# A change to a kernel

A Trainium2 kernel in raw Bass. Each change is traced through the code before it is run; then its result is given, and at the end why.

## The inputs

From the reference program:

~~~python
D_MODEL = 1024
BATCH = 1
SEQ = 512
DEPTH = 2
DEC_BATCH = 8
DEC_SEQ = 1
PAST_LEN = 1024
PAGE_SIZE = 128
N_EVEN = (DEPTH + 1) // 2
N_ODD = DEPTH // 2
FOX_HEADS = 8
FOX_HEAD_DIM = 64
FOX_DIM = FOX_HEADS * FOX_HEAD_DIM
Q_BLOCK = 128
CONV_CH = D_MODEL // 2
CONV_GROUPS = 8
CONV_WIDTH = 31
RET_HEADS = 4
RET_KEY_DIM = D_MODEL // RET_HEADS
RET_VAL_DIM = 2 * D_MODEL // RET_HEADS
RET_CHUNK = 128
FFN_HIDDEN = -(-8 * D_MODEL // (3 * 256)) * 256
EVEN_IN = 3 * FOX_DIM + FOX_HEADS + 2 * CONV_CH
ODD_IN = 2 * RET_HEADS * RET_KEY_DIM + 2 * RET_HEADS * RET_VAL_DIM
EPS = 1e-6
ROPE_BASE = 10000.0
kernel_name = 'fox_conformer_retnet_adaln_step'
~~~

The reference program's inputs, by name, type and shape:

~~~text
x_prompt: float32 [1, 512, 1024]
x_sample: float32 [8, 1, 1024]
cache_k: float32 [1, 80, 128, 8, 64]
cache_v: float32 [1, 80, 128, 8, 64]
cache_logf: float32 [1, 80, 128, 8]
state_conv: float32 [1, 8, 30, 512]
state_ret: float32 [1, 8, 4, 256, 512]
page_table: int32 [8, 8]
c_prompt: float32 [1, 1024]
c_sample: float32 [8, 1024]
ada_w: float32 [2, 1024, 6144]
ada_b: float32 [2, 6144]
norm_mix_g: float32 [2, 1024]
norm_ffn_g: float32 [2, 1024]
w_in_even: float32 [1, 1024, 2568]
b_forget: float32 [1, 8]
conv_w: float32 [1, 31, 512]
conv_b: float32 [1, 512]
conv_norm_g: float32 [1, 512]
conv_norm_b: float32 [1, 512]
w_out_even: float32 [1, 1024, 1024]
w_in_odd: float32 [1, 1024, 6144]
ret_norm_g: float32 [1, 2048]
w_out_odd: float32 [1, 2048, 1024]
w_ffn_gate: float32 [2, 1024, 2816]
w_ffn_up: float32 [2, 1024, 2816]
w_ffn_down: float32 [2, 2816, 1024]
final_norm_g: float32 [1024]
~~~

## The kernel

This version passes the check below. Parts that the changes do not touch are left out, as marked.

~~~python
import math
from contextlib import ExitStack
import concourse.bass as bass
import concourse.mybir as mybir
import numpy as np
P = 128
D = 1024
KD = D // P
L = 512
TB = L // P
NB = 8
T = NB + L
CH = T // 2
HEADS = 8
# ... lines 15 to 19 left out
RH = 4
# ... lines 21 to 33 left out
C_KDEC = C_SIN + T
C_END = C_KDEC + TB * RH
N_IN_EVEN = 0
N_OUT_EVEN = 20
N_FFN = (28, 160)
N_ODD = 96
N_BLOCKS = 228
HEAD_BLOCKS = 12
# ... lines 42 to 54 stand in the diff
    at, out = N_FFN[layer], []
    for _, tiles in THIRDS:
# ... lines 57 to 59 left out
def head_start(h):
    return N_ODD + HEAD_BLOCKS * h + (KD if h == RH - 1 else 0)
# ... lines 62 to 69 left out
def out_start(pair):
    return head_start(2 + pair) + HEAD_BLOCKS
def k_tiles(n):
    for layer in range(2):
        down = ffn_starts(layer)[2][1]
# ... lines 75 to 80 left out
V_CW = V_ADAB + N_ADA
V_END = V_CW + CW * 4
def psum_jobs():
    jobs = [(("xT", k), "D") for k in range(KD)] + [("xs", "D")]
    jobs += [("cT", "D"), ("vec", "D"), (("sc", 0), "D"), (("sc", 1), "D")]
    def norm(i):
        return [(("ss", i, 0), "D"), (("ss", i, 1), "D")]
    jobs += norm(0) + [(("ada", g), "D") for g in range(ADA_FIRST)] + [(("flT", c), "A") for c in range(2)] + [("fl", "D")]
# ... lines 89 to 91 left out
    jobs += [(("ada", g), "D") for g in range(ADA_FIRST, ADA_ATT)]
# ... lines 93 to 97 left out
    for h in range(HEADS):
        if h + 1 < HEADS:
            jobs += [(("ckb", h + 1), "A")]
        for q in range(TB):
            jobs += [(("pt", h, q), "A")]
            if h + 1 < HEADS:
                jobs += [(("s", h + 1, q), "D")]
# ... lines 105 to 113 stand in the diff
    for h in range(RH + 1):
        for q in range(HEAD_BLOCKS):
# ... lines 116 to 120 left out
                jobs += [(("so", h - 1, b), "D")]
            if h > 0 and q == 0:
# ... lines 123 to 128 stand in the diff
            jobs += [(("rkn", h, tb), "A") for tb in range(TB)]
        if h < RH:
            jobs += [(("ra", h, j), "D") for j in range(TB)]
# ... lines 132 to 146 left out
        jobs = psum_jobs()
# ... lines 148 to 165 left out
    def up(self, instruction, sem):
        instruction.then_inc(sem, 1)
        self.count[sem.name] = self.count.get(sem.name, 0) + 1
    def skip(self, sem, n):
        self.count[sem.name] = self.count.get(sem.name, 0) + n
    def own(self, sem, back=0):
# ... lines 172 to 174 left out
def build(nc, A):
# ... lines 176 to 178 left out
    jobs = Jobs()
    at = [(nc.sbuf_base + 63) // 64 * 64]
    def sb(name, shape, dtype=f32):
        t = nc.alloc_sbuf_tensor_at(name, shape, dtype, offset=at[0])
        at[0] += (math.prod(shape[1:]) * 4 + 31) // 32 * 32
        assert at[0] <= nc.sbuf_usable_end, (name, at[0])
        return t
# ... lines 186 to 188 left out
    mod = sb("mod", [P, N_ADA, 9])
    coef = sb("coef", [P, KD, 9])
    raw = sb("raw", [P, 4, KD, P])
# ... lines 192 to 197 left out
    cT = sb("cT", [P, KD, 9])
# ... lines 199 to 202 left out
    h_at = at[0]
# ... lines 204 to 217 left out
    at[0] = h_at
# ... lines 219 to 223 left out
    at[0] = scratch_end
# ... lines 225 to 236 left out
    at[0] = scratch_end
# ... lines 238 to 241 left out
    at[0] = scaled_at
    flt = sb("flt", [HEADS, T])
    at[0] = vt_at
# ... lines 245 to 247 left out
    at[0] = vt_at
    AT = sb("AT", [P, 4, T])
    at[0] = g_at
    CV = sb("CV", [P, 4, T])
    at[0] = gl_at
    CR = sb("CR", [8, T])
    back = sb("back", [8, 4 * P])
    at[0] = h_at
# ... lines 256 to 259 left out
    at[0] = h_at + NB * 512 * 4
    sq4 = sb("sq4", [P, 4, T])
    at[0] = free_at
# ... lines 263 to 266 left out
    at[0] = free_at
# ... lines 268 to 270 left out
    at[0] = h_at + NB * 512 * 4
    vp = sb("vp", [P, 8, 512])
    at[0] = gate_at
    rows_early = sb("rows_early", [9, 2, 512])
    at[0] = vt_at
    rows_late = sb("rows_late", [9, 2, 512])
    at[0] = scratch_end
    spare = sb("spare", [P, 8, KD, P])
    rows_norm = sb("rows_norm", [9, 2, 512])
    at[0] = h_at
    vm = sb("vm", [HEADS, 2, 512])
    at[0] = up_at
# ... lines 283 to 286 left out
    at[0] = us_at
    qsn = sb("qsn", [NB, 512])
    cum8 = sb("cum8", [HEADS, L])
    at[0] = even_end
# ... lines 291 to 296 left out
    at[0] = ko_at
    lg = sb("lg", [NPG, P * HEADS])
    vts = sb("vts", [P, 4, NB])
    at[0] = free_at
    dec = sb("dec", [P, L])
# ... lines 302 to 318 left out
    stat = sb("stat", [NB, 2])
    at[0] = raw_at
# ... lines 321 to 326 stand in the diff
    RSQ = sb("RSQ", [P, 4, T])
    at[0] = g_at
# ... lines 329 to 332 left out
    with ctx:
        def sem(name):
            return ctx.enter_context(nc.semaphore(name))
        Gp = [ctx.enter_context(nc.psum_tensor(f"product{i}", [P, 2, 512], f32)) for i in range(2)]
        Jp = [ctx.enter_context(nc.psum_tensor(f"job{i}", [P, 512], f32)) for i in range(4)]
        ident_loaded, xn_loaded = sem("ident_loaded"), [sem(f"xn_loaded{i}") for i in range(2)]
        x_loaded, rows_loaded, pages_loaded = sem("x_loaded"), sem("rows_loaded"), sem("pages_loaded")
# ... lines 340 to 346 stand in the diff
        stage_stored = [sem(f"stage_stored{i}") for i in range(2)]
        out_done, v_stored = sem("out_done"), sem("v_stored")
        block_done, ada_used, job_done = sem("block_done"), sem("ada_used"), sem("job_done")
        ada_taken = sem("ada_taken")
        sq_used, v_used, st_used = sem("sq_used"), sem("v_used"), sem("st_used")
        vm_used = sem("vm_used")
        slot_act, slot_dve = sem("slot_act"), sem("slot_dve")
        emptied = {"A": sem("emptied_act"), "D": sem("emptied_dve")}
# ... lines 355 to 388 left out
        def wait_job(eng, name):
            eng.wait_ge(job_done, jobs.done(name))
        def wait_emptied(eng, name):
            e, n = jobs.emptied(name)
            eng.wait_ge(emptied[e], n)
# ... lines 394 to 396 left out
        runs, ra, rd = {}, 2, 1
        for name, a, d in (
            [("in_even", 20, 0), ("out_even", 0, KD)]
            + [x for t, (_, n) in enumerate(THIRDS) for x in ((("gu", 0, t), n, n), (("dn", 0, t), 0, KD))]
            + [(("head", h), HEAD_BLOCKS, 0) for h in range(3)] + [(("out", 0), 0, KD), (("head", 3), HEAD_BLOCKS, 0), (("out", 1), 0, KD)]
            + [x for t, (_, n) in enumerate(THIRDS) for x in ((("gu", 1, t), n, n), (("dn", 1, t), 0, KD))]
        ):
            runs[name] = (ra, rd)
            ra, rd = ra + a, rd + d
        N_ROW_LOADS, G_FFN = 13, (5, 47)
        X_BEFORE = (0, 0, 24, 40, 64)
        L_OF = (0, 0, 1, 1)
        def raw_count(n, ada=False):
            if ada:
                before = 0 if n < 4 * ADA_FIRST else N_OUT_EVEN
            else:
# ... lines 413 to 418 stand in the diff
        def st_load(h, b):
# ... lines 420 to 428 left out
        def mod_at(layer, part):
            return layer * 48 + part * KD
        block = ctx.enter_context(nc.Block())
        @block.tensor
        def _(pe):
# ... lines 434 to 455 left out
            bank = open_job("cT")
# ... lines 457 to 463 left out
            turn(bank[:, V_ADAB:V_ADAB + N_ADA], rows_a[:], N_ADA)
# ... lines 465 to 470 left out
            def norm(i):
# ... lines 472 to 481 left out
                for g in ada_norm_groups(i):
                    bank = open_job(("adr", g))
                    for j in range(4):
                        b = 4 * (g % 2) + j
                        pe.wait_ge(spare_loaded, 16 * (8 * i - 8 + b + 1))
                        for k in range(KD):
                            mm = pe.matmul(bank[0:9, j * P:(j + 1) * P], cT[:, k, :], spare[:, b, k, :],
                                           start=k == 0, stop=k == KD - 1)
                    close(mm)
            def norm_turns(i):
                for g in ada_norm_groups(i):
                    ada_turn(g)
            norm(0)
            def ada_block(m):
                g, j = m // 4, m % 4
                if j == 0 and g >= 2:
                    pe.wait_ge(ada_taken, g - 1)
                pe.wait_ge(raw_loaded[j], raw_count(m, ada=True))
                for k in range(KD):
                    mm = pe.matmul(Gp[g % 2][0:9, 0, j * P:(j + 1) * P], cT[:, k, :], raw[:, j, k, :],
                                   start=k == 0, stop=k == KD - 1)
                mm.then_inc(ada_used, 1)
            def ada_turn(g):
# ... lines 505 to 512 stand in the diff
            def ada_groups(first, end, begun=0):
                for g in range(first, end):
                    for j in range(4 if g >= first + begun else 0):
                        ada_block(4 * g + j)
                    if g > first:
                        ada_turn(g - 1)
                ada_turn(end - 1)
            wait_emptied(pe, "cT")
            ada_groups(0, ADA_FIRST)
            def product(j, slot, kt, hi, lo):
                for c in range(2):
                    cols = slice(c * CH, (c + 1) * CH)
                    for k in range(kt):
                        for p, (w, x) in enumerate(((w_lo, hi), (w_hi, lo), (w_hi, hi))):
                            mm = pe.matmul(Gp[slot][:, c, 0:CH], w[:, j, k, :], x[:, k, cols],
                                           start=k == 0 and p == 0, stop=k == kt - 1 and p == 2)
                return mm
            def first_pair(ready, before, n0, kt, hi, lo, base_a, base_d):
                for k in range(kt):
                    pe.wait_ge(ready, before + k + 1)
                    for j in range(2):
# ... lines 534 to 536 left out
                        for c in range(2):
                            for p, (w, x) in enumerate(((w_lo, hi), (w_hi, lo), (w_hi, hi))):
                                mm = pe.matmul(Gp[j][:, c, 0:CH], w[:, j, k, :], x[:, k, c * CH:(c + 1) * CH],
                                               start=k == 0 and p == 0, stop=k == kt - 1 and p == 2)
                        if k == kt - 1:
                            mm.then_inc(block_done, 1)
            def slots_free(base_a, base_d):
                pe.wait_ge(slot_act, base_a)
                if base_d > 0:
                    pe.wait_ge(slot_dve, base_d)
            def run(name, n0, bodies, kt, hi, lo, engine, first=None, between=None):
                base_a, base_d = runs[name]
                if first is None:
                    slots_free(base_a, base_d - 1)
                def body(i, js=range(4)):
                    for j in js:
# ... lines 553 to 555 left out
                        elif engine == "gu":
                            s, base = (slot_act, base_a) if j % 2 == 0 else (slot_dve, base_d)
                            pe.wait_ge(s, base + 2 * i + j // 2)
                        elif engine == "A":
                            pe.wait_ge(slot_act, base_a + 4 * i + j - 1)
                        else:
                            pe.wait_ge(slot_dve, base_d + 4 * i + j - 1)
                        product(j, j % 2, kt, hi, lo).then_inc(block_done, 1)
                if first is not None:
                    first_pair(*first, n0, kt, hi, lo, base_a, base_d)
# ... lines 566 to 579 left out
            def forget_columns():
                wait_emptied(pe, ("flT", 1))
                bank = open_job("fl")
                for b in range(5):
                    c0 = 0 if b == 0 else NB + (b - 1) * P
# ... lines 585 to 588 left out
            pe.wait_ge(slot_act, runs["in_even"][0] + 20)
            pe.wait_ge(slot_act, runs["in_even"][0] + 20)
# ... lines 591 to 666 left out
            for h in range(HEADS):
                if h + 1 < HEADS:
                    cum_rows(h + 1)
                for q in range(TB):
# ... lines 671 to 678 left out
                    for m in range(ada_by(x - 1), ada_by(x)):
                        ada_block(m)
                    if ada_turned(x) is not None:
                        ada_turn(ada_turned(x))
                bank = open_job(("o", h))
                wait_emptied(pe, ("pt", h, TB - 1))
                rows = slice(HD * (h % 2), HD * (h % 2) + HD)
                for b in range(TB):
# ... lines 687 to 698 stand in the diff
                      start=True, stop=False)
            close(pe.matmul(bank[:, :], ones, EX[:].rearrange("p h b g -> p (h b g)"), start=False, stop=True))
# ... lines 701 to 704 left out
            for h in range(HEADS):
                c = C_B64 + HD * (h % 2)
# ... lines 707 to 715 stand in the diff
            bank = open_job("dn")
            pe.wait_ge(samp_dve, 6)
            close(pe.matmul(bank[:, 0:64], ones, small[:, 6, :], start=True, stop=True))
            pe.wait_ge(samp_dve, 7)
            turned = open_job("ov")
# ... lines 721 to 724 left out
                                   one_col[0:HEADS], start=True, stop=True)
                return mm
# ... lines 727 to 732 stand in the diff
                                   start=g == 0, stop=g == 7)
                    mm.then_inc(v_used, 1)
# ... lines 735 to 740 stand in the diff
            def ffn(layer, i):
                norm(i)
                for t, ((_, kt), (n0, n1)) in enumerate(zip(THIRDS, ffn_starts(layer))):
                    run(("gu", layer, t), n0, kt // 2, KD, H_hi, H_lo, "gu", first=(h_ready, KD * i) if t == 0 else None)
                    if t == 0:
                        norm_turns(i)
                    run(("dn", layer, t), n1, 2, kt, G_hi, G_lo, "D",
                        first=(g_ready, G_FFN[layer] + sum(x for _, x in THIRDS[:t])))
            ffn(0, 1)
            norm(2)
            def head_block(h, q):
                base_a, base_d = runs[("head", h)]
                if h == 0 and q < 2:
                    if q == 0:
                        first_pair(h_ready, KD * 2, head_start(0), KD, H_hi, H_lo, base_a, base_d)
# ... lines 756 to 758 left out
                n = head_start(h) + q
                pe.wait_ge(lo_ready, n + 1)
                if q >= 2:
                    pe.wait_ge(slot_act, base_a + q - 1)
                product(n % 4, n % 2, KD, H_hi, H_lo).then_inc(block_done, 1)
# ... lines 764 to 776 left out
            def query(h, b):
                bank = open_job(("so", h, b))
                pe.wait_ge(qs_ready, h + 1)
                pe.wait_ge(st_updated, h * NB + b + 1)
                for d in range(2):
# ... lines 782 to 787 stand in the diff
                        values_of(h - 1, state_at(h, q))
                    if h < RH:
# ... lines 790 to 795 left out
                        over_features("rm", h - 1, (0, 1))
                    elif h > 0 and q == 1:
# ... lines 798 to 803 stand in the diff
                    pe.wait_ge(slot_act, runs[("head", h)][0] + HEAD_BLOCKS)
                    for b in range(TB):
# ... lines 806 to 816 left out
                if h < RH:
                    for j in range(TB):
                        bank = open_job(("ra", h, j))
# ... lines 820 to 836 left out
                if h < RH:
                    wait_emptied(pe, ("ra", h, TB - 1))
# ... lines 839 to 866 left out
        def _(act):
            n = Tally(act)
            def f(out, in_, func, **kw):
                return nc.scalar.activation(out, in_, func, **kw)
# ... lines 871 to 908 left out
            def split_hi(j, m, kt):
                act.wait_ge(raw_loaded[j], raw_count(m) if isinstance(m, int) else m[0])
                if not isinstance(m, int):
                    act.wait_ge(block_done, m[1])
                elif m >= 4:
                    act.wait_ge(block_done, m - 3)
                f(w_hi[:, j, 0:kt, :], raw[:, j, 0:kt, :], ACT.Copy).then_inc(hi_ready, 1)
            def ahead(m):
                if m < N_BLOCKS:
                    split_hi(m % 4, m, k_tiles(m))
            def product_done(m):
                act.wait_ge(block_done, m + 1)
# ... lines 921 to 924 left out
            def take_rows(g):
                act.wait_ge(ada_used, 4 * g + 4)
                if g >= 2:
                    wait_job(act, ("ada", g - 2))
                n.up(f(ada_rows(g), Gp[g % 2][0:9, 0, :], ACT.Copy), ada_taken)
            def take_norm_rows(i):
                for g in ada_norm_groups(i):
                    wait_job(act, ("adr", g))
# ... lines 933 to 963 left out
            def stage_out(name, part, width, dst):
# ... lines 965 to 970 left out
                n.up(f(kn_out[0:part, s, 0:width], bank[0:part, 0:width], ACT.Copy), emptied["A"])
# ... lines 972 to 978 left out
            n.up(f(qsn[:], Jp[jobs.bank("qs")][0:NB, :], ACT.Copy), emptied["A"])
            for b in range(NB):
                wait_job(act, ("qb", b))
                n.up(f(QB[:, b, :], Jp[jobs.bank(("qb", b))][:, :], ACT.Copy, scale=FOX_SCALE), emptied["A"])
# ... lines 983 to 985 left out
            for g in range(ADA_FIRST, ADA_ATT):
                take_rows(g)
# ... lines 988 to 996 left out
            for t in range(4):
# ... lines 998 to 1003 left out
                n.up(f(G_hi[:, 4 + t, :], full[:, t % 2, :], ACT.Copy), ghi_ready)
            wait_job(act, "cumT")
            n.up(f(cum8[:], Jp[jobs.bank("cumT")][0:8, :], ACT.Copy), emptied["A"])
            for b in range(TB):
                stage_out(("kn", b), P, 512, A["k_prompt"][0, 0, b * P:(b + 1) * P].rearrange("p h d -> p (h d)"))
            for b in range(TB):
                wait_job(act, ("vn", b))
                n.up(f(VN[:, b, :], Jp[jobs.bank(("vn", b))][:, :], ACT.Copy), emptied["A"])
# ... lines 1012 to 1015 left out
            def row_of_sums(h):
# ... lines 1017 to 1019 left out
                n.up(f(ckb[:, h % 2, :], Jp[jobs.bank(("ckb", h))][:, :], ACT.Copy), emptied["A"])
            def exps(h, q):
                x = h * TB + q
# ... lines 1023 to 1028 stand in the diff
            for h in range(HEADS):
                if h + 1 < HEADS:
# ... lines 1031 to 1033 left out
                for q in range(TB):
                    wait_job(act, ("pt", h, q))
                    n.up(f(PTS[:, 0:q + 1, q * P:(q + 1) * P],
                           Jp[jobs.bank(("pt", h, q))][:, 0:(q + 1) * P].rearrange("p (b c) -> p b c", c=P),
                           ACT.Copy), emptied["A"])
                    if h + 1 < HEADS:
                        exps(h + 1, q)
                    x = h * TB + q
# ... lines 1042 to 1057 stand in the diff
            n.up(f(small[:, 2, :], Jp[jobs.bank("cl")][:, 0:64], ACT.Copy), emptied["A"])
            act.wait_ge(samp_dve, 5)
            n.up(f(small[:, 4, :], small[:, 4, :], ACT.Exp), samp_act)
            n.up(f(SC[:], SC[:], ACT.Exp), samp_act)
            def gates(layer):
                for t, ((_, kt), (n0, n1)) in enumerate(zip(THIRDS, ffn_starts(layer))):
                    base_a, base_d = runs[("gu", layer, t)]
                    g0 = G_FFN[layer] + sum(x for _, x in THIRDS[:t])
                    def body(i, n0=n0, base_d=base_d, g0=g0):
                        for j in range(4):
                            m = n0 + 4 * i + j + 2
                            jj = (j + 2) % 4
                            if isinstance(i, int):
                                ahead(m)
                            else:
                                split_hi(jj, (16 * (n0 // 4 + ADA_NORM + 1 + (j + 2) // 4) + 16 * i, m - 3), KD)
                            if j % 2 == 0:
                                act.wait_ge(block_done, n0 + 4 * i + j + 1)
                                act.wait_ge(slot_dve, base_d + 2 * i + j // 2 - 1)
                                f(halves(gate[:, j // 2, :]), slot(0), ACT.Silu).then_inc(slot_act, 1)
                            else:
                                act.wait_ge(slot_dve, base_d + 2 * i + j // 2 + 1)
                                f(G_hi[:, ds(2 * i + j // 2, 1), :].rearrange("p o n -> p (o n)"),
                                  full[:, j // 2, :], ACT.Copy).then_inc(ghi_ready, 1)
                    with act.Fori(0, kt // 2 - 1) as i:
                        body(i)
# ... lines 1084 to 1092 stand in the diff
            modulate(1)
            take_norm_rows(1)
# ... lines 1095 to 1099 left out
            def tail(h, q):
# ... lines 1101 to 1104 left out
                elif q == 3:
                    for e in range(4):
                        act.wait_ge(ret_gated, 4 * h + e + 1)
                        n.up(f(G_hi[:, 4 * (h % 2) + e, :], GS[:, e, :], ACT.Copy), ghi_ready)
# ... lines 1109 to 1111 left out
            def decay_state(h, b):
                act.wait_ge(st_loaded[st_slot(h, b)], 16 * st_load(h, b))
                n.up(f(state(h, b), state(h, b), ACT.Copy, scale=GAMMA[h]), st_scaled)
            for h in range(RH + 1):
                for q in range(HEAD_BLOCKS):
                    if h < RH:
                        m = head_start(h) + q
                        ahead(m + 2)
# ... lines 1120 to 1124 left out
                    if h < RH:
# ... lines 1126 to 1129 left out
                        if q < 2:
                            o = f(halves(QK[:, q, :]), src, ACT.Copy)
                        elif q < 4:
                            o = f(halves(QK[:, q, :]), src, ACT.Copy, scale=DK ** -0.5)
                        elif q < 8:
                            o = f(halves(RVT[:, q - 4, :]), src, ACT.Copy)
                        else:
                            o = f(halves(GS[:, q - 8, :]), src, ACT.Silu)
# ... lines 1138 to 1143 stand in the diff
                    for q in range(KD):
                        ahead(out_start(1) + q + 2)
                    break
                for b in range(TB):
                    wait_job(act, ("rvn", h, b))
                    n.up(f(RVN[:, b, :], Jp[jobs.bank(("rvn", h, b))][:, :], ACT.Copy), emptied["A"])
                wait_job(act, ("rvs", h))
                n.up(f(vsn[:], Jp[jobs.bank(("rvs", h))][0:NB, :], ACT.Copy), emptied["A"])
                for b in range(TB):
                    wait_job(act, ("rkn", h, b))
                    c0 = C_KDEC + b * RH + h
                    n.up(f(KDN[:, b, :], Jp[jobs.bank(("rkn", h, b))][:, 0:DK], ACT.Copy,
                           scale=con[:, c0:c0 + 1]), emptied["A"])
                if h > 0:
                    root_rows(h - 1)
                for d in range(2):
# ... lines 1160 to 1162 left out
                    n.up(f(so[:, d, :], Jp[jobs.bank(("rst", h, d))][:, :], ACT.Copy), emptied["A"])
# ... lines 1164 to 1166 left out
                for e in range(4):
# ... lines 1168 to 1170 left out
                    n.up(f(RVT[:, e, NB:T], Jp[jobs.bank(("ro", h, e))][:, :], ACT.Copy), emptied["A"])
                if h == 2:
                    for q in range(KD):
                        ahead(out_start(0) + q + 2)
# ... lines 1175 to 1179 left out
            for f in range(2):
                for b in range(TB + 1):
                    name = ("y", b, f) if b < TB else ("ys", f)
                    if jobs.emptied(name)[0] == "A":
                        part = P if b < TB else NB
                        wait_job(act, name)
                        n.up(nc.scalar.activation(yo[0:part, 5 * f + b, :], Jp[jobs.bank(name)][0:part, :], ACT.Copy),
                             emptied["A"])
        @block.vector
        def _(dve):
# ... lines 1190 to 1197 left out
            def lo(m, j=None, kt=KD):
                if isinstance(m, int):
                    if m >= N_BLOCKS:
                        return
                    j, kt = m % 4, k_tiles(m)
                dve.wait_ge(hi_ready, m + 1)
                v.tensor_tensor(w_lo[:, j, 0:kt, :], raw[:, j, 0:kt, :], w_hi[:, j, 0:kt, :].bitcast(f32),
                                ALU.subtract).then_inc(lo_ready, 1)
# ... lines 1206 to 1211 left out
            n.up(v.tensor_copy(X[:, :, 0:NB], bank[:, 0:KD * NB].rearrange("p (k b) -> p k b", b=NB)), emptied["D"])
            n.up(v.tensor_copy(cT[:].rearrange("p k b -> p (k b)"), bank_of("cT")[:, 0:KD * 9]), emptied["D"])
# ... lines 1214 to 1226 left out
            def modulate(i):
                layer, second = L_OF[i], i % 2
# ... lines 1229 to 1261 left out
            def update(m, n_block, part):
                g = part + m
                dve.wait_ge(block_done, n_block + 1)
# ... lines 1265 to 1275 left out
            def ada_mod(g):
                n.up(v.tensor_tensor(mod[:, 4 * g:4 * g + 4, :],
                                     bank_of(("ada", g))[:, 0:36].rearrange("p (m c) -> p m c", c=9),
                                     vec[:, V_ADAB + 4 * g:V_ADAB + 4 * g + 4].unsqueeze(2).broadcast_to((P, 4, 9)),
                                     ALU.add), emptied["D"])
# ... lines 1281 to 1304 left out
            for m in range(20):
                if m + 2 < N_OUT_EVEN:
                    lo(m + 2)
                if 4 <= m < 8:
                    t = m - 4
                    dve.wait_ge(slot_act, runs["in_even"][0] + m + 1)
# ... lines 1311 to 1336 left out
            for g in range(ADA_FIRST, ADA_ATT):
                ada_mod(g)
# ... lines 1339 to 1375 left out
            for h in range(HEADS):
                for q in range(TB):
# ... lines 1378 to 1382 left out
                    if ada_turned(x) is not None:
                        ada_mod(ada_turned(x))
                    dots(x)
                rows_ = slice(HD * (h % 2), HD * (h % 2) + HD)
# ... lines 1387 to 1395 stand in the diff
                step(v.tensor_tensor(EX[:, :, :, g], EX[:, :, :, g - 1], LT[:, :, :, g - 1], ALU.add))
# ... lines 1397 to 1411 left out
            n.up(v.tensor_reduce(small[0:64, 6, 0:1], bank_of("mt")[0:64, 0:P], AX.X, ALU.max), emptied["D"])
            n.own(emptied["D"])
            n.up(v.tensor_scalar(small[0:64, 7, :], ident[0:64, 0:64], small[0:64, 6, 0:1], None, ALU.mult), samp_dve)
            n.up(v.tensor_tensor(small[:, 5, :], bank_of("mb")[:, 0:64], small[:, 4, :], ALU.max), emptied["D"])
# ... lines 1416 to 1422 left out
            n.up(v.tensor_tensor(small[:, 0, :], bank_of("dn")[:, 0:64], small[:, 4, :], ALU.add), emptied["D"])
# ... lines 1424 to 1434 left out
            for b in range(NB):
# ... lines 1436 to 1438 left out
                n.up(v.tensor_tensor(vm[:, b % 2, :].rearrange("p (h d) -> p h d", d=HD),
                                     Gp[b // 2 % 2][0:HEADS, b % 2, :].rearrange("p (h d) -> p h d", d=HD),
                                     own_head, ALU.mult), vm_ready)
# ... lines 1442 to 1449 stand in the diff
            def ffn(layer, i):
                rstd_parts(i)
                modulate(i)
                ghi0 = 4 + 38 * layer
                for t, ((_, kt), (n0, n1)) in enumerate(zip(THIRDS, ffn_starts(layer))):
                    base_a, base_d = runs[("gu", layer, t)]
                    done = sum(x for _, x in THIRDS[:t])
                    def body(i, n0=n0, base_a=base_a, done=done):
                        for j in range(4):
                            m = n0 + 4 * i + j + 2
                            if isinstance(i, int):
                                lo(m)
                            else:
                                lo(m, (j + 2) % 4, KD)
                            if j % 2 == 0:
                                dve.wait_ge(block_done, n0 + 4 * i + j + 2)
                                dve.wait_ge(slot_act, base_a + 2 * i + j // 2 + 1)
                                dve.wait_ge(ghi_ready, ghi0 + done + 2 * i + j // 2 - 1)
                                dst, up = full[:, j // 2, :], gate[:, j // 2, :]
                                v.tensor_tensor(dst.rearrange("p (c n) -> p c n", c=2), up.rearrange("p (c n) -> p c n", c=2),
                                                Gp[1][:, :, 0:CH], ALU.mult).then_inc(slot_dve, 1)
# ... lines 1471 to 1478 left out
                    if t == 0:
                        for g in ada_norm_groups(i):
                            ada_mod(g)
                    n.skip(slot_dve, kt)
                    n.skip(g_ready, kt)
                    for q in range(KD):
                        lo(n1 + q + 2)
                        update(q, n1 + q, mod_at(layer, 5))
# ... lines 1487 to 1501 left out
            def tail(h, q):
# ... lines 1503 to 1526 left out
                elif q == 3:
# ... lines 1528 to 1542 left out
                    n.up(v.tensor_copy(osum[:], bank[0:NB, :]), emptied["D"])
                else:
                    n.own(emptied["D"])
                    n.up(v.tensor_tensor(osum[:], osum[:], bank[0:NB, :], ALU.add), emptied["D"])
# ... lines 1547 to 1573 left out
            for h in range(RH + 1):
                for q in range(HEAD_BLOCKS):
                    if h < RH:
                        lo(head_start(h) + q + 2)
# ... lines 1578 to 1582 left out
                        new_state(h - 1, state_at(h, q))
                    if h == RH:
# ... lines 1585 to 1590 stand in the diff
                if h == 0:
                    for g in ada_norm_groups(2):
                        ada_mod(g)
# ... lines 1594 to 1601 left out
                if h < RH:
                    dve.wait_ge(dec_loaded, 16 * (h + 1))
                    for j in range(TB):
                        w = L - j * P
                        n.up(v.tensor_tensor(AD[:, j, 0:w], bank_of(("ra", h, j))[:, 0:w], dec[:, 0:w], ALU.mult),
# ... lines 1607 to 1610 left out
                if h < RH:
                    n.own(g_ready)
                    dve.wait_ge(slot_act, runs[("head", h)][0] + HEAD_BLOCKS)
# ... lines 1614 to 1618 left out
                if h in (2, RH):
# ... lines 1620 to 1622 left out
                    for q in range(KD):
                        lo(n0 + q + 2)
# ... lines 1625 to 1634 left out
        def _(pool):
# ... lines 1636 to 1689 left out
            v.indirect_dma_start(lg[:], None, A["cache_logf"][0].rearrange("n p h -> n (p h)"),
                                 bass.IndirectOffsetOnAxis(pt_col[:, 0:1], 0)).then_inc(lg_loaded, 16)
# ... lines 1692 to 1698 stand in the diff
            for b in range(2):
                load_state(0, b)
            for h in range(RH):
                if h == RH - 1:
                    pool.wait_ge(qs_ready, RH)
                    wait_job(pool, ("ra", h, TB - 1))
# ... lines 1705 to 1713 left out
                for b in range(NB):
# ... lines 1715 to 1720 left out
                    elif b < 2:
# ... lines 1722 to 1731 left out
        def _(sp):
# ... lines 1733 to 1741 left out
            def columns(w, k0, kt, c0):
                return w[k0 * P:(k0 + kt) * P, ds(c0, P)].rearrange("(k p) m -> p k m", p=P)
            def load(j, src, kt=KD):
                sp.dma_start(raw[:, j, 0:kt, :], src).then_inc(raw_loaded[j], 16)
            def load_ada(m, layer, c0):
                load(m % 4, columns(A["ada_w"][layer], 0, KD, c0))
            for m in range(4 * ADA_FIRST):
                if m >= 4:
                    sp.wait_ge(ada_used, m - 3)
                load_ada(m, 0, m * P)
            def load_n(n, w, k0, c0, kt=KD):
                if n < 4:
                    sp.wait_ge(ada_used, 4 * ADA_FIRST + n - 3)
                elif N_OUT_EVEN <= n < N_OUT_EVEN + 4:
                    sp.wait_ge(ada_used, 4 * ADA_NORM + n - N_OUT_EVEN - 3)
                else:
                    sp.wait_ge(lo_ready, n - 3)
                load(n % 4, columns(w, k0, kt, c0), kt)
            w = A["w_in_even"][0]
            for n, c0 in enumerate([1544 + P * j for j in range(4)] + [2056 + P * j for j in range(4)]
                                   + [P * j for j in range(12)]):
                load_n(n, w, 0, c0)
# ... lines 1764 to 1770 stand in the diff
                else:
                    sp.wait_ge(ada_used, m - 3)
                load_ada(m, 0, m * P)
            for m in range(4 * ADA_ATT, 4 * ADA_ATT + 4):
                sp.wait_ge(ada_used, m - 3)
                load_ada(m, 0, m * P)
# ... lines 1777 to 1784 left out
            for j in range(4):
                load_n(N_OUT_EVEN + j, A["w_out_even"][0], 0, P * j)
# ... lines 1787 to 1790 left out
            load_spare(1)
            for j in range(4, 8):
                load_n(N_OUT_EVEN + j, A["w_out_even"][0], 0, P * j)
            def ffn(layer):
                wg, wu, wd = A["w_ffn_gate"][layer], A["w_ffn_up"][layer], A["w_ffn_down"][layer]
                for (k0, kt), (n0, n1) in zip(THIRDS, ffn_starts(layer)):
                    with sp.Fori(0, kt // 2) as i:
                        for j in range(4):
                            sp.wait_ge(lo_ready, n0 + 4 * i + j - 3)
                            load(j, columns(wu if j % 2 else wg, 0, KD, (k0 + j // 2) * P + 2 * P * i))
                    with sp.Fori(0, 2) as i:
                        for j in range(4):
                            sp.wait_ge(lo_ready, n1 + 4 * i + j - 3)
                            load(j, columns(wd, k0, kt, 4 * P * i + j * P), kt)
                    if layer == 0 and k0 == 0:
                        wait_job(sp, ("adr", ADA_NORM + 1))
                        load_spare(2)
            ffn(0)
            w = A["w_in_odd"][0]
            for h in range(RH):
                cols = ([h * DK + P * j for j in range(2)] + [D + h * DK + P * j for j in range(2)]
                        + [2 * D + h * DV + P * j for j in range(4)] + [4 * D + h * DV + P * j for j in range(4)])
                for j in range(HEAD_BLOCKS):
                    load_n(head_start(h) + j, w, 0, cols[j])
                if h >= 1:
                    wait_emptied(sp, ("ra", h - 1, TB - 1))
# ... lines 1817 to 1822 stand in the diff
                cols = slice(f * 512, (f + 1) * 512)
                for b in range(TB):
# ... lines 1825 to 1828 left out
            for s in {s.name: s for s in outs}.values():
                sp.wait_ge(s, 16 * sum(o.name == s.name for o in outs))
# ... lines 1831 to 1853 left out
_INS = ["x_prompt", "x_sample", "cache_k", "cache_v", "cache_logf", "state_conv", "state_ret", "page_table",
        "c_prompt", "c_sample", "ada_w", "ada_b", "norm_mix_g", "norm_ffn_g", "w_in_even", "b_forget",
# ... lines 1856 to 1876 left out
~~~

## The check

Each version is built for the chip and then run in the instruction-level simulator with its race detector on. The run must end, and the outputs must be finite and agree with the reference within bounds. A version can fail by a data race, a semaphore race, a deadlock, NaN or inf, wrong values, a read of memory that it has not written, or a refusal by the build. The simulator fills memory that was never written with NaN and refuses most reads of bytes that still belong to an earlier tile. The race detector takes semaphore waits and drains, with what follows from them, as order. Queue order serves between TensorE's matmuls and transposes, except in the row-tile case below; on another engine it does not order a compute instruction's write after an earlier compute instruction's read, whatever the distance. It also counts as data races, when nothing orders them, two engines on one PSUM bank and 32-partition quadrant, reads included; two matmuls from different row tiles of one tiling mode into one bank and quadrant; and two Pool instructions in which different Q7 cores both read or both write the same 16 partitions, the cores being counted from each operand's start partition. A wait on an engine's compute instruction covers its earlier compute instructions. Most reads of SBUF or PSUM bytes last written under another tensor's name are refused, padding included.

## Change 1, to the kernel above

~~~diff
--- before.py
+++ after.py
@@ -42,13 +42,16 @@
 N_ADA = 96
 ADA_FIRST = 4
 ADA_ATT = 8
-ADA_NORM = 20
+ADA_NORM = 18
+ADA_LATE = 22
 def ada_by(x):
-    return 4 * ADA_ATT + 3 * (x + 1) // 2
+    return 4 * ADA_ATT + 4 * (ADA_NORM - 1 - ADA_ATT) * (x + 1) // (HEADS * TB)
 def ada_rows_at(x):
     return ada_by(x) // 4 - 1 if ada_by(x) // 4 > ada_by(x - 1) // 4 else None
 def ada_turned(x):
     return ada_rows_at(x - 1) if x > 0 else None
+LATE_BLOCKS = (2, 2, 1, 1, 1, 1)
+LATE_TURNS = {4: ADA_LATE, 7: ADA_LATE + 1}
 def ada_norm_groups(i):
     return range(ADA_NORM + 2 * (i - 1), ADA_NORM + 2 * i) if i in (1, 2) else ()
 def ffn_starts(layer):
@@ -105,9 +108,9 @@
             if ada_turned(h * TB + q) is not None:
                 jobs += [(("ada", ada_turned(h * TB + q)), "D")]
         jobs += [(("o", h), "D")]
-    jobs += [(("ada", ADA_NORM - 1), "D")]
+    jobs += [(("ada", ADA_NORM - 2), "D")]
     jobs += [("lt", "A"), ("cc", "D"), ("cl", "A"), ("sn", "D")]
-    jobs += [("mt", "D"), ("mb", "D"), ("dn", "D"), ("ov", "D")]
+    jobs += [("mt", "D"), ("mb", "D"), ("dn", "D"), ("ov", "D"), (("ada", ADA_NORM - 1), "D")]
     for i in (1, 2):
         jobs += norm(i) + [(("adr", g), "A") for g in ada_norm_groups(i)]
         jobs += [(("ada", g), "D") for g in ada_norm_groups(i)]
@@ -123,6 +126,8 @@
                 jobs += [(("rm", h - 1, c), "D") for c in range(2)]
             if h > 0 and q == 1:
                 jobs += [(("rv", h - 1, c), "D") for c in range(2)]
+            if h == RH and q in LATE_TURNS:
+                jobs += [(("ada", LATE_TURNS[q]), "D")]
         if h < RH:
             jobs += [(("rvn", h, tb), "A") for tb in range(TB)]
             jobs += [(("rvs", h), "A")]
@@ -321,6 +326,8 @@
     AD = sb("AD", [P, TB, L])
     at[0] = raw_at
     st_a = sb("st_a", [P, 2, 2, DV])
+    at[0] = h_at
+    late = sb("late", [P, 8, KD, P])
     at[0] = qkr_at
     st_q = sb("st_q", [P, 2, 2, DV])
     at[0] = rvn_at
@@ -340,7 +347,7 @@
         raw_loaded = [sem(f"raw_loaded{i}") for i in range(4)]
         k_page = [sem(f"k_page{i}") for i in range(4)]
         v_page = [sem(f"v_page{i}") for i in range(8)]
-        spare_loaded = sem("spare_loaded")
+        spare_loaded, late_used, late_taken = sem("spare_loaded"), sem("late_used"), sem("late_taken")
         lg_loaded, dec_loaded = sem("lg_loaded"), sem("dec_loaded")
         st_loaded = [sem(f"st_loaded{i}") for i in range(6)]
         st_stored = [sem(f"st_stored{i}") for i in range(6)]
@@ -413,6 +420,8 @@
                 before = 4 * ADA_FIRST if n < N_OUT_EVEN else 4 * ADA_NORM
             return 16 * ((n + before) // 4 + 1)
         def ada_rows(g):
+            if g >= ADA_LATE:
+                return dec[0:9, :]
             return (rows_early if g < ADA_ATT else rows_late if g < ADA_NORM else rows_norm)[:, g % 2, :]
         def st_slot(h, b):
             return b % 2 if h < RH - 1 or b >= 6 else b
@@ -505,8 +514,10 @@
                 bank = open_job(("ada", g))
                 if g < ADA_NORM:
                     pe.wait_ge(ada_taken, g + 1)
+                elif g < ADA_LATE:
+                    wait_emptied(pe, ("adr", g))
                 else:
-                    wait_emptied(pe, ("adr", g))
+                    pe.wait_ge(late_taken, g - ADA_LATE + 1)
                 for j in range(4):
                     mm = turn(bank[:, j * 9:(j + 1) * 9], ada_rows(g)[:, j * P:(j + 1) * P], 9)
                 close(mm)
@@ -687,12 +698,14 @@
                     mm = pe.matmul(bank[rows, b * P:L], VN[:, b, h * HD:(h + 1) * HD], PTS[:, b, b * P:L],
                                    start=b == 0, stop=b == TB - 1)
                 close(mm)
-            ada_turn(ADA_NORM - 1)
+            ada_turn(ADA_NORM - 2)
             bank = open_job("lt")
             pe.wait_ge(lg_loaded, 16)
             for h in range(HEADS):
                 mm = turn(bank[:, h * NPG:(h + 1) * NPG], lg[:].rearrange("g (t h) -> g t h", h=HEADS)[:, :, h], NPG)
             close(mm)
+            for m in range(4 * ADA_NORM - 4, 4 * ADA_NORM - 2):
+                ada_block(m)
             bank = open_job("cc")
             pe.wait_ge(samp_dve, 2)
             pe.matmul(bank[:, :], con[:, C_TRI:C_TRI + P], LT[:].rearrange("p h b g -> p (h b g)"),
@@ -707,9 +720,11 @@
                 mm = pe.matmul(bank[:, h * NB:(h + 1) * NB], con[:, c:c + 1].broadcast_to((P, P)),
                                small[:, 3, (h // 2) * NB:(h // 2 + 1) * NB], start=True, stop=True)
             close(mm)
+            ada_block(4 * ADA_NORM - 2)
             bank = open_job("mt")
             pe.wait_ge(samp_dve, 3)
             close(turn(bank[0:64, 0:P], small[:, 5, :]))
+            ada_block(4 * ADA_NORM - 1)
             bank = open_job("mb")
             pe.wait_ge(samp_dve, 4)
             close(pe.matmul(bank[:, 0:64], ones[0:64, :], small[0:64, 7, :], start=True, stop=True))
@@ -727,6 +742,8 @@
             for b in range(NB):
                 if b >= 4:
                     pe.wait_ge(vm_ready, b - 3)
+                elif b == 2:
+                    pe.wait_ge(ada_taken, ADA_NORM)
                 for g in range(8):
                     pe.wait_ge(v_page[g], 16 * (b + 1))
                     mm = pe.matmul(Gp[b // 2 % 2][0:HEADS, b % 2, :], SC[:, :, b, g], vp[:, g, :],
@@ -735,6 +752,7 @@
                 if b >= 1:
                     gather(b - 1).then_inc(vm_used, 1)
             close(gather(NB - 1))
+            ada_turn(ADA_NORM - 1)
             pe.wait_ge(g_ready, 5)
             wait_emptied(pe, ("o", HEADS - 1))
             run("out_even", N_OUT_EVEN, 2, KD, G_hi, G_lo, "D")
@@ -782,6 +800,18 @@
                     mm = pe.matmul(bank[0:NB, :], qz[:, d, b * NB:(b + 1) * NB], state(h, b)[:, d, :],
                                    start=d == 0, stop=d == 1)
                 close(mm)
+            def late_step(q):
+                if q < len(LATE_BLOCKS):
+                    for b in range(sum(LATE_BLOCKS[:q]), sum(LATE_BLOCKS[:q + 1])):
+                        pe.wait_ge(spare_loaded, 16 * (16 + b + 1))
+                        if b == 0:
+                            pe.wait_ge(slot_act, runs[("head", RH - 1)][0] + HEAD_BLOCKS)
+                        for k in range(KD):
+                            mm = pe.matmul(Gp[b // 4][0:9, 0, b % 4 * P:(b % 4 + 1) * P], cT[:, k, :], late[:, b, k, :],
+                                           start=k == 0, stop=k == KD - 1)
+                        mm.then_inc(late_used, 1)
+                if q in LATE_TURNS:
+                    ada_turn(LATE_TURNS[q])
             for h in range(RH + 1):
                 for q in range(HEAD_BLOCKS):
                     if state_at(h, q) is not None:
@@ -798,6 +828,8 @@
                         pe.wait_ge(pair_pool, 2 * h)
                         pe.wait_ge(pair_dve, 2 * h)
                         over_features("rv", h - 1, (0, 2))
+                    if h == RH:
+                        late_step(q)
                 if h == 0:
                     norm_turns(2)
                 if h < RH:
@@ -1023,6 +1055,11 @@
                 act.wait_ge(max_ready, x + 1)
                 w = SS[:, q, 0:(q + 1) * P]
                 n.up(f(w, w, ACT.Exp, bias=nm[:, x:x + 1], accum_out=rs[:, x:x + 1]), exp_ready)
+            def load_ada(m):
+                act.wait_ge(ada_used, m - 3)
+                layer, c0 = m // 48, m % 48 * P
+                act.dma_start(raw[:, m % 4, :, :], A["ada_w"][layer][:, c0:c0 + P].rearrange("(k p) m -> p k m", p=P)
+                              ).then_inc(raw_loaded[m % 4], 16)
             row_of_sums(0)
             for q in range(TB):
                 exps(0, q)
@@ -1042,16 +1079,12 @@
                     if ada_rows_at(x) is not None:
                         take_rows(ada_rows_at(x))
                     for m in range(ada_by(x - 2) + 4 if x else ada_by(-1) + 4, min(ada_by(x - 1) + 4, 4 * ADA_NORM)):
-                        act.wait_ge(ada_used, m - 3)
-                        layer, c0 = m // 48, m % 48 * P
-                        act.dma_start(raw[:, m % 4, :, :],
-                                      A["ada_w"][layer][:, c0:c0 + P].rearrange("(k p) m -> p k m", p=P)
-                                      ).then_inc(raw_loaded[m % 4], 16)
+                        load_ada(m)
                 wait_job(act, ("o", h))
                 rows_ = slice(HD * (h % 2), HD * (h % 2) + HD)
                 n.up(f(G_hi[rows_, h // 2, NB:T], Jp[jobs.bank(("o", h))][rows_, :], ACT.Copy), ohi_ready)
-            ahead(N_OUT_EVEN)
-            ahead(N_OUT_EVEN + 1)
+            for m in range(ada_by(HEADS * TB - 2) + 4, 4 * ADA_NORM):
+                load_ada(m)
             wait_job(act, "lt")
             n.up(f(LT[:].rearrange("p h b g -> p (h b g)"), Jp[jobs.bank("lt")][:, :], ACT.Copy), emptied["A"])
             wait_job(act, "cl")
@@ -1084,9 +1117,12 @@
                     body(kt // 2 - 1)
                     for q in range(KD):
                         ahead(n1 + q + 2)
+            take_rows(ADA_NORM - 1)
             act.wait_ge(pages_loaded, 32)
             act.wait_ge(v_stored, 16 * TB)
             value_pages(act, 1)
+            ahead(N_OUT_EVEN)
+            ahead(N_OUT_EVEN + 1)
             for q in range(KD):
                 ahead(N_OUT_EVEN + q + 2)
             squares(1)
@@ -1138,6 +1174,14 @@
                         n.up(o, slot_act)
                     if h > 0:
                         tail(h - 1, q)
+                    if h == RH and q in (2, 6):
+                        g = ADA_LATE + q // 4
+                        act.wait_ge(late_used, 4 * (q // 4) + 4)
+                        if q == 2:
+                            wait_emptied(act, ("ra", RH - 1, TB - 1))
+                        else:
+                            wait_job(act, ("ada", g - 1))
+                        n.up(f(ada_rows(g), Gp[q // 4][0:9, 0, :], ACT.Copy), late_taken)
                 if h == RH:
                     root_rows(h - 1)
                 if h == RH:
@@ -1387,9 +1431,7 @@
                 dve.wait_ge(ohi_ready, h + 1)
                 n.up(minus_hi(G_lo[rows_, h // 2, NB:T], bank_of(("o", h))[rows_, :], G_hi[rows_, h // 2, NB:T]),
                      emptied["D"])
-            ada_mod(ADA_NORM - 1)
-            lo(N_OUT_EVEN)
-            lo(N_OUT_EVEN + 1)
+            ada_mod(ADA_NORM - 2)
             wait_emptied(dve, "lt")
             step(v.memset(EX[:, :, :, 0], 0.0))
             for g in range(1, 8):
@@ -1442,8 +1484,11 @@
             n.up(v.tensor_tensor(full_s[:, 0:4, :], full_s[:, 0:4, :],
                                  bank_of("ov")[:, 0:32].rearrange("p (t b) -> p t b", b=NB), ALU.add), emptied["D"])
             n.own(emptied["D"])
+            ada_mod(ADA_NORM - 1)
             step(v.tensor_copy(G_hi[:, 0:4, 0:NB], full_s[:, 0:4, :]))
             n.up(minus_hi(G_lo[:, 0:4, 0:NB], full_s[:, 0:4, :], G_hi[:, 0:4, 0:NB]), g_ready)
+            lo(N_OUT_EVEN)
+            lo(N_OUT_EVEN + 1)
             for q in range(KD):
                 lo(N_OUT_EVEN + q + 2)
                 update(q, N_OUT_EVEN + q, mod_at(0, 2))
@@ -1585,6 +1630,8 @@
                         if query_at(h, q) is not None:
                             add_row(h - 1, query_at(h, q))
                         tail(h - 1, q)
+                        if q in LATE_TURNS:
+                            ada_mod(LATE_TURNS[q])
                     if h < RH and q in (4, 6):
                         dve.wait_ge(slot_act, runs[("head", h)][0] + q - 2)
                         rope(q - 4)
@@ -1692,7 +1739,7 @@
             sum_squares(1)
             sum_squares(2)
             pool.wait_ge(h_ready, KD * 3)
-            wait_job(pool, ("ada", N_ADA // 4 - 1))
+            wait_job(pool, ("ada", ADA_LATE - 1))
             def load_state(h, b):
                 pool.dma_start(state(h, b), A["state_ret"][0, b, h].rearrange("(d p) e -> p d e", p=P)
                                ).then_inc(st_loaded[st_slot(h, b)], 16)
@@ -1764,7 +1811,7 @@
             def load_spare(i):
                 for b in range(8):
                     c0 = (4 * ADA_NORM + 8 * (i - 1) + b - 48) * P
-                    sp.dma_start(spare[:, b, :, :], columns(A["ada_w"][1], 0, KD, c0)).then_inc(spare_loaded, 16)
+                    sp.dma_start((late if i == 3 else spare)[:, b, :, :], columns(A["ada_w"][1], 0, KD, c0)).then_inc(spare_loaded, 16)
             for m in range(4 * ADA_FIRST, 4 * ADA_ATT):
                 if m < 4 * ADA_FIRST + 4:
                     sp.wait_ge(lo_ready, N_OUT_EVEN + m - 4 * ADA_FIRST - 3)
@@ -1817,6 +1864,9 @@
                 sp.dma_start(dec[:], A["decay"][h]).then_inc(dec_loaded, 16)
                 if h >= 2:
                     for j in range(KD):
+                        if h == RH - 1 and j == 4:
+                            sp.wait_ge(block_done, head_start(h) + HEAD_BLOCKS)
+                            load_spare(3)
                         load_n(out_start(h - 2) + j, A["w_out_odd"][0], (h - 2) * KD, P * j)
             ffn(1)
             for f in range(2):
~~~

### Trace

1. Hunks in order.
- Constants: ADA_NORM goes from 20 to 18, ADA_LATE = 22, `ada_by` is rewritten, and LATE_BLOCKS and LATE_TURNS are new.
- Jobs: ("ada",16) follows the "o" jobs, ("ada",17) follows "ov", and ("ada",22) and ("ada",23) enter the h == RH pass at q = 4 and 7.
- SBUF: `late` [P,8,KD,P] at h_at. Semaphores: late_used, late_taken.
- `ada_rows` returns `dec[0:9, :]` for g >= 22, and `ada_turn` waits late_taken.
- PE: blocks 68 to 71 are spread over the sample section, with a wait at b == 2, turn 17 after the gathers, and `late_step`.
- ACT: `load_ada`, loads of the last blocks, `take_rows(17)` and `ahead` moved, late row copies at q = 2 and 6.
- DVE: ada_mod(16), ada_mod(17), `lo(20)` and `lo(21)` moved, ada_mod of the late groups.
- Pool waits for job ("ada",21). SP: `load_spare(3)` goes into `late`.

2. Group coverage. Attention covers blocks from 32, norms take groups 18, 19 and 20, 21, and late takes 22, 23. load_spare(i) has c0 = (72 + 8(i-1) + b - 48)·128. With i = 3, b = 0..7 this is columns 40..47 times 128, so the last slice ends at block 48, the width of one layer. These are layer 1, part 5, at mod 88..95. `mod_at(1, 5)` = 88 is read only by the layer 1 down update, which comes after the late turns.

3. Attention schedule. ada_by(x) = 32 + 36(x+1)//32: x = -1 gives 32, x = 0 gives 33, x = 15 gives 50, x = 30 gives 66, x = 31 gives 68. A step is at most 2, so no two groups cross in one x. At x = 31, 68//4 = 17 exceeds 66//4 = 16, so ACT takes rows 16, and the turn after "o" is ADA_NORM-2 = 16. That agrees with the job list.

4. Loads. ACT covers range(36,37) at x = 1 and stops at ada_by(30)+4 = 70 at x = 31. The new loop is range(ada_by(30)+4, 72), that is 70 and 71. They wait ada_used 67 and 68, and PE has issued blocks 66 and 67 by x = 31. There is no gap and no cycle.

5. Raw counts. For n = 20, raw_count is 16·((20+72)//4+1) = 16·24. Slot 0 has 18 ada loads, 5 from n = 0,4,..,16, and this one: 24. load_n(20) waits ada_used 69, which is block 68, the slot's last ada user. n = 23 waits 72. The symbolic count in `gates` uses ADA_NORM also.

6. Does Gp[1] collide in the sample section? Block 68 opens group 17 and waits ada_taken 16, so group 15, the previous user of Gp[1], was copied out. Value products b = 0, 1 use Gp[0], whose group 16 was taken before turn 16 (`ada_taken, g + 1`). Products b = 2, 3 use Gp[1], and `pe.wait_ge(ada_taken, ADA_NORM)` at b == 2 covers the copy. Later b are behind vm_ready.

7. Can this cycle? ACT reaches take_rows(17) after the exps, which need samp_dve 5. DVE needs "mt" and "mb", and PE puts blocks 70 and 71 before those. Their loads were issued earlier by ACT. After that take_rows needs ada_used 72, already produced, and job 15. value_pages on ACT follows, with no wait of PE on later ACT work. `ahead(20)` and `lo(20)` moved behind the value phase on both engines, and PE needs them only in run("out_even"). SP's load_n(24) waits lo_ready 21 after load_spare(1) has been issued. It closes.

8. DVE order: "ov" emptied, `n.own`, ada_mod(17), then `step`. The own wait covers full_s before it is read, and the emptied order matches the jobs.

9. rows_late now lives longer: ACT writes rows_late[:,1,:] late in the sample section and PE reads it after gather 7. It sits at vt_at, and `spare` sits at scratch_end with 32 KiB. Can load_spare(1) land on it? The lines before `load_spare(1)` (1787 to 1790) and the value of vt_at are left out, so this stays undecided on the printed text.

10. `late` bytes: 8·8·128·4 = 32768. One H tensor has 8·520·4 = 16640, so the pair has 33280; a placement at h_at is consistent with lying inside H_hi and H_lo, although their declaration is left out. SP waits block_done head_start(3)+12 = 140+12 = 152, so blocks up to 151, the last head readers of H, are complete. Out blocks read G. RSQ is placed at rvn_at, not there.

11. SP order: out(1) j = 0..3 are n = 152..155, waiting lo_ready 149..152. All come from head 3's lo calls, which reach block 153. Then block_done 152, then eight loads. Nothing there waits on the h == RH pass.

12. spare_loaded: 16 loads came before, so late block b waits 16·(17+b). The Trainium skill's DMA page warns that several in-flight DMAs on one semaphore can fill one another's counts. The norms use the same form with the same eight loads on the SP queue and pass under this detector; the new batch has the same shape. Real silicon may be less kind, but the check is the simulator.

13. late_step: q0 takes b0,1; q1 takes b2,3; then b4..b7 at q2..q5. The first block waits slot_act base+12, so ACT has drained both Gp slots of head 3. ACT q = 2 waits late_used 4, met after PE q1. PE q = 4 turns 22 after late_taken 1. ACT q = 6 waits late_used 8, met after PE q5, and job ("ada",22), so dec is not overwritten while PE reads. PE q = 7 waits late_taken 2. DVE follows at q = 4 and 7. No engine waits backwards.

14. Banks: ACT reads Gp[0] bank 0 while PE writes Gp[1] bank 0, so these are different banks. Per the PSUM page of the Trainium skill, `start` clears bits and not data, so finished neighbouring column blocks survive. out(1) rewrites Gp after PE has waited late_taken 2.

15. dec: DVE's last read is job ("ra",3,3), and `wait_emptied(act, ("ra", RH - 1, TB - 1))` orders the write, with the last dec DMA behind dec_loaded. Nine rows are written under the name dec and nine read. fp32 PSUM to SBUF on ACT is legal.

16. H is rewritten by modulate(3) only after out(1), whose PE blocks follow the late reads. Pool's wait for ("ada",21) covers the last reader of spare and of rows_norm.

17. Weighing: no printed line gives a fault. The riskiest new access that can be closed is the DMA into `late`, closed by `sp.wait_ge(block_done, head_start(h) + HEAD_BLOCKS)`. The residual doubt is the longer life of rows_late against unseen neighbours, which would show as a data race. The forecast is a pass.

Verdict before the run: it passes the check (chance of passing: 66 in 100).

### Result

The version failed with a semaphore race.

~~~text
SemaphoreRace: PE (I-7857) waits for semaphore $122 spare_loaded >= 272, which can be met by SP (I-17082) (incremented it to 272) and also by SP (I-17089) (incremented it to 384): on hardware the wait may pass after either.
~~~

## Trying a fix

Step 12 raised this hazard. The message names block b = 0: 16 * 17 = 272 waits for SP I-17082, while I-17089, eighth of the batch, reaches 384 unordered against it. The repair must wait for the whole batch, 16 * 24; separate semaphores would cure it too, at more lines.

~~~diff
--- before.py
+++ after.py
@@ -804,5 +804,5 @@
                 if q < len(LATE_BLOCKS):
                     for b in range(sum(LATE_BLOCKS[:q]), sum(LATE_BLOCKS[:q + 1])):
-                        pe.wait_ge(spare_loaded, 16 * (16 + b + 1))
+                        pe.wait_ge(spare_loaded, 16 * 24)
                         if b == 0:
                             pe.wait_ge(slot_act, runs[("head", RH - 1)][0] + HEAD_BLOCKS)
~~~

Three batches of eight loads make 384 in all, so the wait passes only when every increment has arrived, and no later one exists. SP issues the eight loads after block 151 without a wait between them, so no cycle arises. The norm waits have the same form but drew no message; likely later loads' waits already cover their batches. The remaining risk is a hidden fault, chiefly the longer life of rows_late. Chance of passing: 77 in 100.

The patched version passed the check.

The pass confirms that waiting for 384 before the late blocks removes the race; the patched version was not run on a chip. It is a cure: 384 is the last count of the three batches. Given up is that a late block may start before the later loads of its batch have arrived. "must wait for the whole batch" is too strong, as the same text grants. Why the norm waits drew no message was a guess; `norm` keeps the stepped form.

## Why change 1 failed

An uncounted increment is safe if ordered after the wait or after the counted increments. The eight loads of `load_spare(3)`, issued with no wait between them and free to spread over several engines, give neither for the wait at 272. The Trainium skill's DMA page wants one semaphore per in-flight slot, and reports stale data on a chip where a later DMA fills the count. The norms were likely protected by later SP loads that PE consumes first: out_even's j = 4..7 before `norm(1)`, the ffn's before `norm(2)`.

The trace in hindsight. Step 12 went wrong. It quoted the right hazard, then closed it with "The norms use the same form with the same eight loads on the SP queue and pass under this detector; the new batch has the same shape." It took equal form for equal order and did not ask what PE had already waited for. The printed SP code puts `load_spare(3)` before `load_n` for j = 4..7 of out(1), while `late_step(q)` places the late blocks ahead of out(1). PE therefore reaches its first late wait with no load behind the batch consumed. Its remark that silicon "may be less kind, but the check is the simulator" drew the wrong comfort, since the check enforces this rule as well.

Step 17's "no printed line gives a fault" does not hold: `load_spare(3)` and the stepped wait in `late_step` are printed. Step 17 also called the DMA into `late` closed by the `block_done` wait. That wait orders the overwrite of H; it says nothing about the data's arrival. The doubt in step 9 about `rows_late` was no fault the check finds: the patched version keeps that placement and passed.

To carry over. When a change adds a batch of DMAs to a shared semaphore with stepped waits, check for each wait that every increment it does not count is ordered after the wait or after the increments it counts. A wait is also harmless where the waiting engine already knows the whole batch complete through an earlier wait. A similar batch that passes proves nothing unless the same order holds for the new consumer.
